# A change to a kernel

A Trainium2 kernel in raw Bass. Each change is traced through the code before it is run; then its result is given, and at the end why.

## The inputs

From the reference program:

~~~python
D_MODEL = 1024
BATCH = 1
SEQ = 128
DEPTH = 2
DEC_BATCH = 1
DEC_SEQ = 256
PAST_LEN = 128
GRID_W = 64
CHUNK = 128
QBLOCK = 128
WINDOW = 128
ROPE_THETA = 10000.0
EPS = 1e-6
NEG_INF = -1e30
A_WIDTH = 512
A_GROUPS = 4
A_GDIM = A_WIDTH // A_GROUPS
B_HEADS = 8
B_KV_HEADS = 2
B_GROUP = B_HEADS // B_KV_HEADS
B_HEAD_DIM = 64
B_WIDTH = B_HEADS * B_HEAD_DIM
B_SCALE = B_HEAD_DIM ** -0.5
EVEN_IN = 2 * A_WIDTH + B_WIDTH + 2 * B_KV_HEADS * B_HEAD_DIM
EVEN_SPLIT = (A_WIDTH, 2 * A_WIDTH, 2 * A_WIDTH + B_WIDTH, 2 * A_WIDTH + B_WIDTH + B_KV_HEADS * B_HEAD_DIM)
C_HEADS = 16
C_Q_LORA = 384
C_KV_LORA = 256
C_NOPE = 64
C_ROPE = 32
C_QK = C_NOPE + C_ROPE
C_V = 64
C_SCALE = C_QK ** -0.5
ODD_IN = C_Q_LORA + C_KV_LORA + C_ROPE
N_GROUPS = 4
EXPERTS_PER_GROUP = 8
N_EXPERTS = N_GROUPS * EXPERTS_PER_GROUP
TOP_K = 2
D_EXPERT = 256
kernel_name = "hybrid_diffusion_prefix_trunk_step"
f32 = jnp.float32
~~~

The reference program's inputs, by name, type and shape:

~~~text
x_prompt: float32 [1, 128, 1024]
x_sample: float32 [1, 256, 1024]
cache_l0_k: float32 [1, 128, 2, 64]
cache_l0_v: float32 [1, 128, 2, 64]
cache_l1_ckv: float32 [1, 128, 256]
cache_l1_kpe: float32 [1, 128, 32]
c: float32 [1, 1024]
c_ctx: float32 [1024]
l0_g_norm1: float32 [1024]
l0_g_norm2: float32 [1024]
l0_w_ada: float32 [1024, 6144]
l0_b_ada: float32 [6144]
l0_w_in: float32 [1024, 1792]
l0_g_vnorm: float32 [512]
l0_w_s: float32 [4, 128, 128]
l0_b_s: float32 [4, 128]
l0_g_q: float32 [64]
l0_g_k: float32 [64]
l0_sink: float32 [8]
l0_w_o: float32 [1024, 1024]
l0_w_rg: float32 [1024, 4]
l0_b_rg: float32 [4]
l0_w_re: float32 [1024, 32]
l0_b_re: float32 [32]
l0_w1: float32 [32, 1024, 256]
l0_w3: float32 [32, 1024, 256]
l0_w2: float32 [32, 256, 1024]
l1_g_norm1: float32 [1024]
l1_g_norm2: float32 [1024]
l1_w_ada: float32 [1024, 6144]
l1_b_ada: float32 [6144]
l1_w_in: float32 [1024, 672]
l1_g_qa: float32 [384]
l1_w_uq: float32 [384, 1536]
l1_g_kva: float32 [256]
l1_w_ukv: float32 [256, 2048]
l1_g_q: float32 [96]
l1_g_k: float32 [96]
l1_w_o: float32 [1024, 1024]
l1_w_rg: float32 [1024, 4]
l1_b_rg: float32 [4]
l1_w_re: float32 [1024, 32]
l1_b_re: float32 [32]
l1_w1: float32 [32, 1024, 256]
l1_w3: float32 [32, 1024, 256]
l1_w2: float32 [32, 256, 1024]
~~~

## The kernel

This version passes the check below. Parts that the changes do not touch are left out, as marked.

~~~python
import math
from contextlib import ExitStack
import numpy as np
import concourse.bass as bass
from concourse import mybir
P = 128
D = 1024
KD = D // P
NT = 3
N_LAYERS = 2
EPS = 1e-6
NEG = -1e30
# ... lines 13 to 20 left out
QK = 96
# ... lines 22 to 28 left out
NE = NG * EPG
# ... lines 30 to 34 left out
RING = 12
SLOT = 2048
# ... lines 37 to 77 left out
SEMS = """cond_in early_in late_in ov_turns_sp ov_turns_act filled fill_done v_out cache_in ring_full0 ring_full1 ring_full2 ring_full3 ring_full4 ring_full5
# ... lines 79 to 82 left out
 att_in_psum att_ready catT_in_psum catT_act catT_dve y_in_psum x_updated
 z1_in_psum z1_sums z1_roots cqkv_ready cqkvT_in_psum cqkvT_ready l1_out prep_in_psum prep_squares
 prep_sums prep_roots prep_ready prepT_in_psum prepT_act prepT_dve
 logits_in_psum gexp_in gexp_out eexp_in eexp_out picks_ready rank_in_psum nover_ready
# ... lines 87 to 93 stand in the diff
    ALU, ACT, AX = mybir.AluOpType, mybir.ActivationFunctionType, mybir.AxisListType.X
    ctx = ExitStack()
    with ctx:
        S = {name: ctx.enter_context(nc.semaphore(name)) for name in SEMS}
# ... lines 98 to 100 left out
        ring = sb("ring", RING, SLOT)
        x = sb("x_tiles", NT, D)
        AB = sb("scale_shift", 4 * D)
        G = sb("gate_rows", 2, D)
# ... lines 105 to 122 left out
        ss = sb("sums_of_squares", 64)
        st = sb("softmax_stats", 4, 16)
        W = sb("scratch", 10 * D)
        tabi = sb("pair_index", N_LAYERS, 6, dt=i32)
        ovi = sb("overflow_blocks", N_LAYERS, 16, dt=i32)
        gates = sb("gates", NT, 2)
        ps = ctx.enter_context(nc.psum_tensor("psum", [P, 8, 512], f32))
        ident = con[:, C_ID:C_ID + P]
        iota = con[:, C_IOTA:C_IOTA + 64]
        def view(tile, at, *shape):
            n = math.prod(shape)
            v = tile[:, at:at + n]
            if len(shape) == 1:
                return v
            names = "abc"[:len(shape)]
            return v.rearrange(f"p ({' '.join(names)}) -> p {' '.join(names)}",
                               **dict(zip(names[1:], shape[1:])))
        def over(ap, axis, shape):
            return ap.unsqueeze(axis).to_broadcast(shape)
        hT = view(W, 0, NT, KD, P)
        h3 = view(W, 3 * D, NT, D)
        cat0 = view(W, 3 * D, NT, D)
# ... lines 145 to 163 left out
        cat1 = view(W, 8192, 2, D)
        cqn = view(AB, 0, NT, Q_LORA)
        ckvn = view(AB, NT * Q_LORA, NT, KV_LORA)
        kw = view(AB, 0, HALF, QK)
        sq1 = view(AB, 768, HALF, QK)
# ... lines 169 to 186 stand in the diff
        def cond_of(t):
            return 0 if t == 0 else 1
        MIX0 = [(t, i) for t in range(NT) for i in range(4)]
        SWEEPS = [(s, hb, t) for s in range(2) for hb in range(2) for t in ((0,), (1, 2))[s]]
# ... lines 191 to 203 left out
        def bc_source(n):
            l, v, c, hf = n // 24, n % 24 // 4, n % 4 // 2, n % 2
            chunk = 2 * v + hf
            return l, chunk // 4, 32 * (chunk % 4), c, hf
        def bc_target(n):
            v, c, hf = n % 24 // 4, n % 4 // 2, n % 2
            if v % 3 == 2:
                return G[:, c, hf * 512:(hf + 1) * 512]
# ... lines 212 to 218 stand in the diff
            def free(unit):
                last = unit - RING
                if last >= U_MOE[0] and last < U_WIN1:
                    e, n = divmod(last - U_MOE[0], 3)
                    sp.wait_ge(S["up_done" if n < 2 else "down_done"], e + 1)
                elif last >= 0:
                    sp.wait_ge(S["units_used"], used(last))
            def load(unit, dst_floats, src, dims=None):
                slot = unit % RING
                free(unit)
                dst = ring[:, slot, 0:dst_floats]
                if dims:
                    dst = dst.rearrange("p (k n) -> p k n", k=dims)
                sp.dma_start(dst, src).then_inc(ring_full[slot], 16)
# ... lines 233 to 240 left out
            def load_expert(l, e, u, n):
                slot = 3 * u + n
                w = A[f"l{l}_{('w1', 'w3', 'w2')[n]}"]
                if n < 2:
                    src = w[bass.ds(e, 1)].rearrange("e (p k) f -> p (e k f)", k=KD)
                    dst = ring[:, slot, :]
                else:
                    src = w[bass.ds(e, 1)].rearrange("e (k p) d -> p (e k) d", p=P)
                    dst = ring[:, slot, :].rearrange("p (k d) -> p k d", k=2)
                sp.dma_start(dst, src).then_inc(ring_full[slot], 16)
            def load_experts(l):
# ... lines 252 to 255 left out
                with sp.Fori(1, NE // 4) as i:
                    for u in range(4):
                        for n in range(3):
                            sp.wait_ge(S["up_done" if n < 2 else "down_done"], i * 4 + (l * NE + u - 3))
                            load_expert(l, i * 4 + u, u, n)
# ... lines 261 to 281 stand in the diff
                           (cT[:, 1, :], A["c"].rearrange("a (p k) -> p (a k)", p=P)))
            for dst, src in early_loads:
                sp.dma_start(dst, src).then_inc(S["cond_in"], 16)
# ... lines 285 to 296 left out
            overflow(0)
# ... lines 298 to 303 stand in the diff
                load(U_UKV + k, SLOT, A["l1_w_ukv"][k * P:(k + 1) * P, :])
# ... lines 305 to 308 left out
        def _(pe):
# ... lines 310 to 324 left out
            def broadcasts(first, count):
                for n in range(first, first + count):
# ... lines 327 to 345 stand in the diff
            def scores(l, b):
# ... lines 347 to 377 left out
            def weighted_values(l, b):
# ... lines 379 to 382 left out
                if gb >= 1:
                    pe.wait_ge(S["att_ready"], gb)
                pT = (pT0, pT1)[l]
                tiles = 1 if t == 0 else 3
# ... lines 387 to 396 left out
            def attention(l, todo, between=None):
                scores(l, todo[0])
                for n, b in enumerate(todo):
# ... lines 400 to 403 left out
                    transpose_probs(l, b)
# ... lines 405 to 421 stand in the diff
                    if t in (0, 1, 2) and k % 2 == 0:
# ... lines 423 to 429 stand in the diff
                    if release and k % 2:
                        last.then_inc(S["units_used"], 1)
                if not release:
                    last.then_inc(S["y_in_psum"], 1)
# ... lines 434 to 446 left out
            def up(u, slot):
                par = u % 2
                mine = xT[:, u // 2, :, par * SLOTS:(par + 1) * SLOTS]
                for k in range(KD):
                    for n in range(2):
                        last = nc.tensor.matmul(ps[64 * n:64 * n + 64, 2 + par, 0:DE], mine[:, k, :],
                                                ring[:, slot + n, k * DE:(k + 1) * DE],
                                                start=k == 0, stop=k == KD - 1)
                return last
# ... lines 456 to 459 left out
            def down(par, slot):
                for k in range(2):
                    for n in range(2):
                        last = nc.tensor.matmul(ps[64 * n:64 * n + 64, 5 + par, :], hhT[:, par, k, :],
                                                ring[:, slot, k * D + n * 512:k * D + (n + 1) * 512],
                                                start=k == 0, stop=k == 1)
                return last
            def experts(l):
                base = l * NE
# ... lines 469 to 483 left out
                def rest(e):
                    pe.wait_ge(S["hh_ready"], e + (base + 1))
                    transpose_hh().then_inc(S["hhT_in_psum"], 1)
                pe.wait_ge(S["rows_ready"], base + 2)
# ... lines 488 to 503 left out
            def overflow(l):
                pe.wait_ge(S["route_ready"], l + 1)
                count = pe.value_load(ovi[0:1, l, 15:16], min_val=0, max_val=OVER)
                with pe.Fori(0, OVER) as b:
                    with pe.If(b < count):
                        pe.wait_ge(S[f"ov_rows{l}"], b + 1)
# ... lines 510 to 531 stand in the diff
                for t in range(NT):
# ... lines 533 to 553 left out
            for g in range(A_GROUPS):
                last = nc.tensor.transpose(ps[:, 6, g * P:(g + 1) * P], ws[:, g, :], ident)
# ... lines 556 to 562 stand in the diff
                    arrived(unit)
# ... lines 564 to 579 left out
            pe.wait_ge(S["bc_ready"], 12)
# ... lines 581 to 590 left out
            for t in range(NT):
# ... lines 592 to 596 left out
                for i in range(5):
                    out = ps[:, 2 * t, i * P:(i + 1) * P] if i < 4 else ps[:, 2 * t + 1, 0:P]
                    last = nc.tensor.transpose(out, qk[:, i * P:(i + 1) * P], ident)
                last.then_inc(S["qkT_in_psum"], 1)
            pe.wait_ge(S["qkT_ready"], 3)
# ... lines 602 to 617 stand in the diff
                    for n, (c0, c1) in enumerate(((0, Q_LORA), (Q_LORA, ODD_IN))):
                        last = nc.tensor.matmul(ps[:, 2 * t + n, 0:c1 - c0], hT[:, t, k, :],
                                                ring[:, (U_WIN1 + u) % RING, c * ODD_IN + c0:c * ODD_IN + c1],
# ... lines 621 to 626 left out
            for t in (3, 0, 1, 2):
# ... lines 628 to 631 left out
                for k in range(2):
                    src = ckvc if t == 3 else ckvn[:, t, :]
# ... lines 634 to 636 left out
            def expand(n, prep):
                kind, s, hb, t, j = prep
                base = 2 * (n % 2)
# ... lines 640 to 667 left out
            pe.wait_ge(S["bc_ready"], 36)
            for sweep, preps in enumerate(PREPS):
# ... lines 670 to 677 left out
                attention(1, batches(1, sweep))
# ... lines 679 to 687 stand in the diff
        @block.scalar
        def _(act):
            chain = [0]
            def link(ins):
                chain[0] += 1
                ins.then_inc(S["act_chain"], 1)
                act.wait_ge(S["act_chain"], chain[0])
            def spread(vec, n):
                return vec.rearrange("(a n) -> a n", a=1).to_broadcast([P, n])
            def early(dst, src):
                act.dma_start(dst, src).then_inc(S["early_in"], 16)
            def late(dst, src):
                act.dma_start(dst, src).then_inc(S["late_in"], 16)
# ... lines 701 to 729 left out
            act.wait_ge(S["cond_in"], 32)
# ... lines 731 to 756 stand in the diff
                nc.scalar.copy(kT0[:, 0 if t == 0 else t + 1, :], ps[:, 2 * t + 1, 0:P]).then_inc(S["qkT_ready"], 1)
            def exps(l, b):
# ... lines 759 to 768 left out
                for hd in range(2):
                    last = nc.scalar.activation(probs[:, par, hd, 0:nk], ps[:, 2 * par + hd, 0:nk], ACT.Exp,
                                                bias=st[:, gb % 4, 4 + hd:5 + hd], scale=scale,
                                                accum_out=st[:, gb % 4, 10 + hd:11 + hd])
                last.then_inc(S["probs_ready"], 1)
            def evac_pT(l, b):
# ... lines 775 to 780 left out
                if t == 0:
                    nc.scalar.copy(pT[:, par, 0, 0:P], ps[:, 4, 0:P]).then_inc(S["pT_act"], 1)
# ... lines 783 to 791 left out
            def evac_cat(n):
# ... lines 793 to 800 stand in the diff
                    act.wait_ge(S["up_done"], e + (base + 1))
                    nc.scalar.activation(silu, ps[0:64, 2 + u % 2, 0:DE], ACT.Silu).then_inc(S["silu_ready"], 1)
                def evac_hh(e, u):
                    act.wait_ge(S["hhT_in_psum"], e + (base + 1))
# ... lines 805 to 807 left out
                def store(e, u, i):
                    par = u % 2
                    act.wait_ge(S["down_done"], e + (base + 1))
                    act.wait_ge(S[f"y_out{par}"], i * 64 + 32 * (base // 2 + u // 2 + 1))
                    nc.scalar.copy(ysb[:, par, :], ps[:, 5 + par, :]).then_inc(S["y_evac"], 1)
                    act.wait_ge(S["y_evac"], e + (base + 3))
# ... lines 814 to 829 left out
            def overflow(l):
# ... lines 831 to 834 left out
                with act.Fori(0, OVER) as b:
                    with act.If(b < count):
# ... lines 837 to 841 left out
                        act.wait_ge(S[f"ov_y{l}"], b + 1)
                        nc.scalar.copy(ysb[:, 0, :], ps[:, 5, :]).then_inc(S[f"ov_evac{l}"], 1)
                        act.wait_ge(S[f"ov_evac{l}"], b + 1)
# ... lines 845 to 848 left out
                        act.sem_inc(S["ov_turns_act"], 1)
                    act.end_ifs()
                act.sem_inc(S["moe_done_gather"], 1)
            def router(l):
                act.wait_ge(S["gexp_in"], l + 1)
                nc.scalar.activation(view(W, RB + 450, 12), view(W, RB + 450, 12), ACT.Exp).then_inc(S["gexp_out"], 1)
                act.wait_ge(S["eexp_in"], l + 1)
                nc.scalar.activation(view(W, RB + 470, 3), view(W, RB + 470, 3), ACT.Exp).then_inc(S["eexp_out"], 1)
            broadcasts(0, 8)
            act.wait_ge(S["late_in"], LATE * 16)
            rms(0)
            act.wait_ge(S["ws_in_psum"], 1)
            nc.scalar.copy(wsT[:, :, :], ps[:, 6, :].rearrange("p (g t) -> p g t", g=A_GROUPS))\
# ... lines 862 to 868 stand in the diff
                    .then_inc(S["v_in"], 1)
# ... lines 870 to 873 left out
            nc.scalar.activation(ss[:, 36:39], ss[:, 32:35], ACT.Sqrt, bias=eps[:, :]).then_inc(S["var_roots"], 1)
            act.wait_ge(S["units_used"], used(U_WIN_QK + 3))
            for t in range(NT):
# ... lines 877 to 882 left out
                if t == 0:
                    act.wait_ge(S["z_act_done"], 1)
                    act.dma_start(O[3].rearrange("a s h d -> (a s) (h d)"), v0[:, 0, :]).then_inc(S["v_out"], 16)
                act.wait_ge(S["sums_ready"], t + 1)
                nc.scalar.activation(ss[:, 20:30], ss[:, 8:18], ACT.Sqrt, bias=eps[:, :]).then_inc(S["roots_ready"], 1)
                if t == 0:
                    broadcasts(8, 4)
                if t:
# ... lines 891 to 910 stand in the diff
                else:
                    act.wait_ge(S["units_used"], used(U_WIN1 + 2))
                link(nc.scalar.activation(junk[:, 0:Q_LORA], ps[:, 2 * t, 0:Q_LORA], ACT.Square,
                                          scale=Q_LORA ** -0.5, accum_out=ss[:, t:t + 1]))
# ... lines 915 to 922 left out
            act.dma_start(O[5].rearrange("a s d -> (a s) d"), kpe[:, 0, :]).then_inc(S["v_out"], 16)
            nc.scalar.activation(ss[:, 8:14], ss[:, 0:6], ACT.Sqrt, bias=eps[:, :]).then_inc(S["z1_roots"], 1)
# ... lines 925 to 932 left out
            def square_prep(n, prep):
                kind, s, hb, t, j = prep
                base = 2 * (n % 2)
# ... lines 936 to 954 left out
            def evac_prep(n, prep):
                kind, s, hb, t, j = prep
                act.wait_ge(S["prepT_in_psum"], n + 1)
                src = ps[0:QK, 4 + 2 * (n % 2), :].rearrange("p (h q) -> p h q", h=4)
                dst = kT1[0:QK, 0:4, j, :] if kind == "kv" else qT1[0:QK, 0:4, :]
                nc.scalar.copy(dst, src).then_inc(S["prepT_act"], 1)
            for sweep, preps in enumerate(PREPS):
# ... lines 962 to 967 left out
                attention(1, batches(1, sweep))
# ... lines 969 to 978 stand in the diff
            overflow(1)
            act.wait_ge(S["x_updated"], 12)
# ... lines 981 to 986 left out
        def _(dve):
            V = nc.vector
            chain = [0]
            def link(ins):
                chain[0] += 1
                ins.then_inc(S["dve_chain"], 1)
                dve.wait_ge(S["dve_chain"], chain[0])
            def modulation(l, r):
                dve.wait_ge(S["units_used"], used(U_ADA[l][r] + KD - 1))
                row = m[:, l, r, :]
                if r == 1:
                    V.tensor_tensor(row, ps[:, 7, :], row, ALU.add).then_inc(S["m_ready"], 1)
                    return
                link(V.tensor_tensor(row, ps[:, 7, :], row, ALU.add))
# ... lines 1001 to 1031 stand in the diff
                for n in range(2):
                    link(V.tensor_tensor(tmps[:, :, n::2], xs[:, :, 1 - n::2],
# ... lines 1034 to 1069 left out
            def normalize(l, b):
# ... lines 1071 to 1078 left out
                if l == 0:
                    dst = cat0[:, t, 512:1024].rearrange("p (v i d) -> p v i d", v=2, i=4)[:, :, i, :]
                else:
                    sweep = (gb - len(MIX0)) // 4
                    at = SWEEPS[sweep][1] * 512 + i * P
                    dst = cat1[:, max(t - 1, 0), at:at + P].rearrange("p (v d) -> p v d", v=2)
                V.tensor_tensor(dst, ps[:, 6, 0:P].rearrange("p (v d) -> p v d", v=2), r, ALU.mult)\
                    .then_inc(S["att_ready"], 1)
            def attention(l, todo):
                maxima(l, todo[0])
                for n, b in enumerate(todo):
                    if n + 1 < len(todo):
                        maxima(l, todo[n + 1])
                    evac_pT(l, b)
# ... lines 1093 to 1113 stand in the diff
                dve.wait_ge(S["x_updated"], x_after(n))
            def first_max(src, pri, key, top, mask, n):
                link(V.tensor_reduce(top, src, AX, ALU.max))
                link(V.tensor_tensor(key, src, over(top, 2, [P, NT, n]), ALU.is_equal))
# ... lines 1118 to 1120 left out
            def router(l):
# ... lines 1122 to 1154 left out
                obe = new(OVER)
# ... lines 1156 to 1162 stand in the diff
                V.tensor_tensor(gexp, lgg, over(top[0], 2, [P, NT, NG]), ALU.subtract).then_inc(S["gexp_in"], 1)
# ... lines 1164 to 1179 left out
                V.tensor_tensor(picks, pick2[0], pick2[1], ALU.add).then_inc(S["picks_ready"], 1)
# ... lines 1181 to 1218 left out
                for k in range(2):
                    dst = slotm if k == 0 else hit
# ... lines 1221 to 1239 left out
            def experts(l):
                base = l * NE
# ... lines 1242 to 1265 left out
            def overflow(l):
# ... lines 1267 to 1269 left out
                with dve.Fori(0, OVER) as b:
                    with dve.If(b < count):
                        one_hot(0, bass.ds(b + NE, 1), S[f"ov_rows{l}"])
                        dve.wait_ge(S[f"ov_gathered{l}"], b + 1)
                        V.tensor_copy(xT[:, 0, :, 0:SLOTS], ps[:, 0, :].rearrange("p (k s) -> p k s", k=KD))\
# ... lines 1275 to 1293 stand in the diff
            V.memset(eps[:, :], EPS)
            V.memset(ones[:, :], 1.0).then_inc(S["tiles_cleared"], 1)
            def mixed():
                for t in range(NT):
                    dve.wait_ge(S["mixed_in_psum"], t + 1)
                    for g in range(A_GROUPS):
                        part = slice(g * P, (g + 1) * P)
                        last = V.scalar_tensor_tensor(out=cat0[:, t, part], in0=ps[:, 6, part],
                                                      scalar=bsT[:, g:g + 1], in1=ua[:, t, part],
                                                      op0=ALU.add, op1=ALU.mult)
                    last.then_inc(S["a_ready"], 1)
# ... lines 1305 to 1312 stand in the diff
                link(V.bn_aggr(ss[:, 46 + 2 * t:48 + 2 * t], ss[:, 40:46]))
            V.tensor_copy(ss[:, 32:35], ss[:, 47:53:2]).then_inc(S["var_ready"], 1)
            dve.wait_ge(S["var_roots"], 1)
            link(V.reciprocal(ss[:, 60:63], ss[:, 36:39]))
# ... lines 1317 to 1351 left out
            for n, b in enumerate(todo):
# ... lines 1353 to 1356 left out
                    normalize(0, todo[n - 1])
# ... lines 1358 to 1374 stand in the diff
                V.scalar_tensor_tensor(out=cqn[:, t, :], in0=ps[:, 2 * t, 0:Q_LORA], scalar=ss[:, 16 + t:17 + t],
# ... lines 1376 to 1379 left out
            def prep(n, p):
                kind, s, hb, t, j = p
                base = 2 * (n % 2)
# ... lines 1383 to 1416 left out
            def evac_prep(n, p):
                kind, s, hb, t, j = p
                dve.wait_ge(S["prepT_in_psum"], n + 1)
                src = ps[0:QK, 5 + 2 * (n % 2), :].rearrange("p (h q) -> p h q", h=4)
                dst = kT1[0:QK, 4:8, j, :] if kind == "kv" else qT1[0:QK, 4:8, :]
                V.tensor_copy(dst, src).then_inc(S["prepT_dve"], 1)
            for sweep, preps in enumerate(PREPS):
# ... lines 1424 to 1426 left out
                    if n:
                        evac_prep(at + n - 1, preps[n - 1])
# ... lines 1429 to 1449 stand in the diff
                pool.dma_start(Y[NE * SLOTS + n:NE * SLOTS + n + count, :], x[0:count, 0, :])\
                    .then_inc(S["filled"], 16)
            pool.wait_ge(S["filled"], 16 * (-(-OVER * SLOTS // P)))
            pool.sem_inc(S["fill_done"], 1)
            for l in range(N_LAYERS):
# ... lines 1455 to 1461 left out
                pool.wait_ge(S["moe_done_gather"], l + 1)
# ... lines 1463 to 1471 stand in the diff
def x_after(n):
    return n + 1 if n < 3 else n + 4
EARLY = 1 + N_LAYERS * 8
# ... lines 1475 to 1490 left out
~~~

## The check

Each version is built for the chip and then run in the instruction-level simulator with its race detector on. The run must end, and the outputs must be finite and agree with the reference within bounds. A version can fail by a data race, a semaphore race, a deadlock, NaN or inf, wrong values, a read of memory that it has not written, or a refusal by the build. The simulator fills memory that was never written with NaN and refuses most reads of bytes that still belong to an earlier tile.

## Change 1, to the kernel above

~~~diff
--- before.py
+++ after.py
@@ -87,7 +87,7 @@
  ofs_in_psum route_ready rows_ready gathered xT_ready silu_ready hh_ready hhT_in_psum
  hhT_ready y_evac y_out0 y_out1 moe_done_gather pair_rows0 pair_rows1 pair_rows2 pair_rows3 pair_rows4
  pair_rows5 pair_read out_done act_chain dve_chain
- ov_w0 ov_w1 ov_rows0 ov_rows1 ov_gathered0 ov_gathered1 ov_xT0 ov_xT1 ov_h0 ov_h1 ov_silu0 ov_silu1
+ ov_free0 ov_free1 ov_w0 ov_w1 ov_rows0 ov_rows1 ov_gathered0 ov_gathered1 ov_xT0 ov_xT1 ov_h0 ov_h1 ov_silu0 ov_silu1
  ov_hh0 ov_hh1 ov_hhT0 ov_hhT1 ov_hhTs0 ov_hhTs1 ov_y0 ov_y1 ov_evac0 ov_evac1 ov_out0 ov_out1""".split()
 def trunk(nc, A, O, Y):
     f32, i32 = mybir.dt.float32, mybir.dt.int32
@@ -169,18 +169,21 @@
         rt1 = view(AB, 3072, HALF, ROPE)
         probs1 = view(AB, 0, 2, 2, 384)
         pT1 = view(AB, 1536, 2, 3, 256)
-        tmp = view(AB, 1024, D)
-        catT = view(AB, 2048, 2, KD, P)
+        def catT_of(n):
+            return view(AB, 0, KD, P) if n == 3 else view(W, 6144 + n % 2 * D, KD, P)
         junk = view(W, 9216, D)
+        def tmp_of(n):
+            at = 8192 if n < 3 else 5120
+            return view(AB, 1024, D) if n == 3 else view(W, at, D)
         hp = view(W, 0, NT, KD, P)
-        hmod = view(W, 3072, D)
-        h2T = view(W, 4096, 2, KD, P)
+        h2T = view(W, 3072, 2, KD, P)
         rows = view(W, 3072, 2, NT, 2 * SLOTS)
         silu = W[64:128, 4480:4736]
         hh = W[:, 4736:4992]
         hhT = view(W, 5120, 2, 2, SLOTS)
         ysb = view(W, 5376, 2, 512)
-        pair = view(W, 0, 4, D)
+        def pair(t, k):
+            return ring[:, 6 + t, k * D:(k + 1) * D]
         slotm = view(W, 6400, NT, NB)
         RB = 6400 + NT * NB
         xT = view(W, 6656, 2, KD, 2 * SLOTS)
@@ -212,7 +215,9 @@
             at = ((1 - v % 3) * 2 + c) * D + hf * 512
             return AB[:, at:at + 512]
         def bc_bank(n):
-            return 6 if n % 12 >= 8 else n % 4
+            if n % 24 in range(8, 12):
+                return 6
+            return 2 + n % 2 if n % 24 in range(12, 20) else n % 4
         block = ctx.enter_context(nc.Block())
         @block.sync
         def _(sp):
@@ -261,21 +266,21 @@
             def overflow(l):
                 sp.wait_ge(S["route_ready"], l + 1)
                 count = sp.value_load(ovi[0:1, l, 15:16], min_val=0, max_val=OVER)
-                sp.wait_ge(S["up_done"], (l + 1) * NE - 3)
-                sp.wait_ge(S["down_done"], (l + 1) * NE - 3)
+                sp.wait_ge(S["up_done"], (l + 1) * NE - 2)
+                sp.wait_ge(S["down_done"], (l + 1) * NE - 2)
                 with sp.Fori(0, OVER) as b:
                     with sp.If(b < count):
+                        sp.wait_ge(S[f"ov_free{l}"], b + 1)
                         e = sp.value_load(ovi[0:1, l, bass.ds(b, 1)], min_val=0, max_val=NE - 1)
                         for n, name in enumerate(("w1", "w3", "w2")):
                             w = A[f"l{l}_{name}"]
                             if n < 2:
                                 src = w[bass.ds(e, 1)].rearrange("e (p k) f -> p (e k f)", k=KD)
-                                dst = ring[:, n, :]
+                                dst = ring[:, 3 + n, :]
                             else:
                                 src = w[bass.ds(e, 1)].rearrange("e (k p) d -> p (e k) d", p=P)
-                                dst = ring[:, n, :].rearrange("p (k d) -> p k d", k=2)
+                                dst = ring[:, 3 + n, :].rearrange("p (k d) -> p k d", k=2)
                             sp.dma_start(dst, src).then_inc(S[f"ov_w{l}"], 16)
-                        sp.wait_ge(S[f"ov_evac{l}"], b + 1)
                         sp.sem_inc(S["ov_turns_sp"], 1)
                     sp.end_ifs()
             early_loads = ((cT[:, 0, :], A["c_ctx"].rearrange("(p k) -> p k", p=P)),
@@ -298,6 +303,8 @@
             for n, (k0, k1) in enumerate(((0, 3), (3, 6), (6, 8))):
                 load(U_WIN1 + n, (k1 - k0) * ODD_IN,
                      A["l1_w_in"][k0 * P:k1 * P, :].rearrange("(k p) n -> p k n", p=P), k1 - k0)
+            sp.wait_ge(S["moe_done_gather"], 1)
+            sp.wait_ge(S["x_updated"], 6)
             for k in range(3):
                 load(U_UQ + k, C_HEADS * QK, A["l1_w_uq"][k * P:(k + 1) * P, :])
             for k in range(2):
@@ -327,19 +334,19 @@
                     l, r, row, c, hf = bc_source(n)
                     pe.wait_ge(S["m_ready"], 3 * l + r + 1)
                     bank = bc_bank(n)
-                    if n >= 4:
-                        pe.wait_ge(S["bc_ready"], n if bank == 6 else n - 3)
+                    before = [i for i in range(n) if bc_bank(i) == bank]
+                    if before:
+                        pe.wait_ge(S["bc_ready"], before[-1] + 1)
                     nc.tensor.matmul(ps[:, bank, :], con[row:row + 32, C_SEL + c * P:C_SEL + (c + 1) * P],
                                      m[row:row + 32, l, r, :], start=True, stop=True)\
                         .then_inc(S["bc_in_psum"], 1)
-            def transpose_h(stage, src, permuted=False):
+            def transpose_h(stage, src, t):
                 pe.wait_ge(S["bc_ready"], 12 * stage + 8)
-                for t in range(NT):
-                    pe.wait_ge(S["h_ready"], 3 * stage + t + 1)
-                    for k in range(KD):
-                        chunk = src[:, t, k, :] if permuted else src[:, t, k * P:(k + 1) * P]
-                        last = nc.tensor.transpose(ps[:, 2 * t + k // 4, k % 4 * P:(k % 4 + 1) * P], chunk, ident)
-                    last.then_inc(S["hT_in_psum"], 1)
+                pe.wait_ge(S["h_ready"], 3 * stage + t + 1)
+                for k in range(KD):
+                    chunk = src[:, t, k, :] if stage % 2 else src[:, t, k * P:(k + 1) * P]
+                    last = nc.tensor.transpose(ps[:, 2 * t + k // 4, k % 4 * P:(k % 4 + 1) * P], chunk, ident)
+                last.then_inc(S["hT_in_psum"], 1)
             def wait_hT(stage, tiles=NT):
                 pe.wait_ge(S["hT_act"], 3 * stage + tiles)
                 pe.wait_ge(S["hT_dve"], 3 * stage + tiles)
@@ -405,17 +412,19 @@
                     if n:
                         weighted_values(l, todo[n - 1])
                 weighted_values(l, todo[-1])
-            def out_projection(l, n, t, src, release):
+            def out_projection(l, n, t, src, release, rows=(0, 0)):
                 base = 2 * (n % 2)
+                catT = catT_of(n)
                 pe.wait_ge(S["att_ready"], att_count(l, t))
                 if n == 1:
                     pe.wait_ge(S["m_ready"], 6)
                 for k in range(KD):
-                    last = nc.tensor.transpose(ps[:, base + k // 4, k % 4 * P:(k % 4 + 1) * P],
+                    last = nc.tensor.transpose(ps[:, k // 4, k % 4 * P:(k % 4 + 1) * P],
                                                src[:, k * P:(k + 1) * P], ident)
                     if n == 4 and k == 0:
                         last.then_inc(S["units_used"], 5)
                 last.then_inc(S["catT_in_psum"], 1)
+                broadcasts(*rows)
                 pe.wait_ge(S["catT_act"], n + 1)
                 pe.wait_ge(S["catT_dve"], n + 1)
                 for k in range(KD):
@@ -423,7 +432,7 @@
                         arrived(U_WO[l] + k // 2)
                     for hf in range(2):
                         last = nc.tensor.matmul(ps[:, 4 + base + hf, :],
-                                                catT[:, n % 2, k, :],
+                                                catT[:, k, :],
                                                 ring[:, (U_WO[l] + k // 2) % RING,
                                                      k % 2 * D + hf * 512:k % 2 * D + (hf + 1) * 512],
                                                 start=k == 0, stop=k == KD - 1)
@@ -510,22 +519,27 @@
                         gather_one().then_inc(S[f"ov_gathered{l}"], 1)
                         pe.wait_ge(S[f"ov_xT{l}"], b + 1)
                         pe.wait_ge(S[f"ov_w{l}"], b * 48 + 48)
-                        up(0, 0).then_inc(S[f"ov_h{l}"], 1)
+                        up(0, 3).then_inc(S[f"ov_h{l}"], 1)
                         pe.wait_ge(S[f"ov_hh{l}"], b + 1)
                         transpose_hh().then_inc(S[f"ov_hhT{l}"], 1)
                         pe.wait_ge(S[f"ov_hhTs{l}"], b + 1)
-                        down(0, 2).then_inc(S[f"ov_y{l}"], 1)
+                        down(0, 5).then_inc(S[f"ov_y{l}"], 1)
                     pe.end_ifs()
             def router(l):
-                for t in range(NT):
+                def logits(t):
                     wait_hT(2 * l + 1, t + 1)
                     for k in range(KD):
                         last = nc.tensor.matmul(ps[:, 6, t * 36:(t + 1) * 36], h2T[:, t % 2, k, :],
                                                 wr[:, l, k, :], start=k == 0, stop=k == KD - 1)
                     last.then_inc(S["logits_in_psum"], 1)
-                pe.wait_ge(S["gexp_in"], l + 1)
-                broadcasts(24 * l + 20, 4)
-                pe.wait_ge(S["bc_ready"], 24 * l + 24)
+                transpose_h(2 * l + 1, hp, 0)
+                transpose_h(2 * l + 1, hp, 1)
+                logits(0)
+                logits(1)
+                transpose_h(2 * l + 1, hp, 2)
+                logits(2)
+                broadcasts(24 * l + 20, 12 if l == 0 else 4)
+                pe.wait_ge(S["bc_ready"], 32 if l == 0 else 48)
                 pe.wait_ge(S["picks_ready"], l + 1)
                 picks = view(W, RB, NT, NE)
                 tri = con[:, C_TRI:C_TRI + P]
@@ -556,7 +570,8 @@
             last.then_inc(S["ws_in_psum"], 1)
             pe.wait_ge(S["ws_ready"], 1)
             nc.tensor.transpose(ps[:, 6, 0:P], kc[:, :], ident).then_inc(S["kc_in_psum"], 1)
-            transpose_h(0, h3)
+            for t in range(NT):
+                transpose_h(0, h3, t)
             def project0(first, width, columns, signal):
                 for k in range(KD):
                     unit = first + k // 2
@@ -602,16 +617,13 @@
             pe.wait_ge(S["a_ready"], 3)
             attention(0, batches(0), lambda n: [ada_unit(1, 2 * n), ada_unit(1, 2 * n + 1)])
             for t in range(NT):
-                out_projection(0, t, t, cat0[:, t, :], t == 2)
-            broadcasts(12, 8)
-            transpose_h(1, hp, True)
+                out_projection(0, t, t, cat0[:, t, :], t == 2, ((12, 4), (16, 4), (0, 0))[t])
             router(0)
             experts(0)
             overflow(0)
-            broadcasts(24, 8)
-            transpose_h(2, h3)
-            for t in range(NT):
-                wait_hT(2)
+            for t in range(NT):
+                transpose_h(2, h3, t)
+                wait_hT(2, t + 1)
                 for k in range(KD):
                     u, c = divmod(k, 3)
                     arrived(U_WIN1 + u)
@@ -679,9 +691,7 @@
                 if sweep == 1:
                     out_projection(1, 3, 0, cat1[:, 0, :], False)
             for t in (1, 2):
-                out_projection(1, 3 + t, t, cat1[:, t - 1, :], t == 2)
-            broadcasts(36, 8)
-            transpose_h(3, hp, True)
+                out_projection(1, 3 + t, t, cat1[:, t - 1, :], t == 2, (32 + 4 * t, 4))
             router(1)
             experts(1)
             overflow(1)
@@ -731,26 +741,30 @@
             act.wait_ge(S["tiles_cleared"], 2)
             nc.scalar.activation(scT[:, :, 0:2], cT[:, :, :].rearrange("p c k -> p k c"), ACT.Silu)\
                 .then_inc(S["cond_ready"], 1)
-            def rms(stage):
-                for t in range(NT):
+            def rms(stage, tiles=range(NT)):
+                for t in tiles:
                     if stage:
                         act.wait_ge(S["x_updated"], 3 * stage + t - 2)
-                    link(nc.scalar.activation(junk[:, :], x[:, t, :], ACT.Square, accum_out=ss[:, t:t + 1]))
+                    squares = view(W, t * D, D) if stage % 2 else h3[:, t, :]
+                    link(nc.scalar.activation(squares, x[:, t, :], ACT.Square, accum_out=ss[:, t:t + 1]))
                     nc.scalar.activation(ss[:, 4 + t:5 + t], ss[:, t:t + 1], ACT.Sqrt, bias=eps[:, :],
                                          scale=1.0 / D).then_inc(S["rms_ready"], 1)
             def broadcasts(first, count):
                 for n in range(first, first + count):
-                    if n in (12, 20, 24, 32, 36, 44):
+                    if n in (20, 32, 44):
                         act.wait_ge(S["x_updated"], n // 12 * 3)
+                    elif n == 24:
+                        act.wait_ge(S["h_ready"], 6)
+                    elif n in (12, 36):
+                        act.wait_ge(S["att_ready"], len(MIX0) if n == 12 else len(MIX0) + 4 * len(SWEEPS))
                     act.wait_ge(S["bc_in_psum"], n + 1)
                     nc.scalar.copy(bc_target(n), ps[:, bc_bank(n), :]).then_inc(S["bc_ready"], 1)
-            def evac_h(stage, dst, dbuf):
-                for t in range(NT):
-                    act.wait_ge(S["hT_in_psum"], 3 * stage + t + 1)
-                    if dbuf and t == 2:
-                        act.wait_ge(S["logits_in_psum"], 3 * (stage // 2) + 1)
-                    nc.scalar.copy(dst[:, t % 2 if dbuf else t, 0:4, :],
-                                   ps[:, 2 * t, :].rearrange("p (k q) -> p k q", k=4)).then_inc(S["hT_act"], 1)
+            def evac_h(stage, dst, t):
+                act.wait_ge(S["hT_in_psum"], 3 * stage + t + 1)
+                if stage % 2 and t == 2:
+                    act.wait_ge(S["logits_in_psum"], 3 * (stage // 2) + 1)
+                nc.scalar.copy(dst[:, t % 2 if stage % 2 else t, 0:4, :],
+                               ps[:, 2 * t, :].rearrange("p (k q) -> p k q", k=4)).then_inc(S["hT_act"], 1)
             def evac_qkT(t):
                 act.wait_ge(S["qkT_in_psum"], t + 1)
                 nc.scalar.copy(qT0[:, t, :, :], ps[:, 2 * t, :].rearrange("p (i q) -> p i q", i=4))
@@ -793,8 +807,8 @@
                 act.wait_ge(S["catT_in_psum"], n + 1)
                 if n >= 2:
                     act.wait_ge(S["x_updated"], x_after(n - 2))
-                nc.scalar.copy(catT[:, n % 2, 0:4, :],
-                               ps[:, 2 * (n % 2), :].rearrange("p (k q) -> p k q", k=4)).then_inc(S["catT_act"], 1)
+                nc.scalar.copy(catT_of(n)[:, 0:4, :],
+                               ps[:, 0, :].rearrange("p (k q) -> p k q", k=4)).then_inc(S["catT_act"], 1)
             def experts(l):
                 base = l * NE
                 def gate(e, u):
@@ -862,7 +876,8 @@
                 .then_inc(S["ws_ready"], 1)
             act.wait_ge(S["kc_in_psum"], 1)
             nc.scalar.copy(kT0[:, 1, :], ps[:, 6, 0:P]).then_inc(S["kc_ready"], 1)
-            evac_h(0, hT, False)
+            for t in range(NT):
+                evac_h(0, hT, t)
             act.wait_ge(S["units_used"], used(U_WIN_UV + 3))
             for t in range(NT):
                 nc.scalar.activation(va[:, t, :], ps[:, 2 * t + 1, :], ACT.Gelu_apprx_tanh)\
@@ -891,20 +906,26 @@
                     evac_qkT(t - 1)
             evac_qkT(2)
             attention(0, batches(0))
-            for n in range(NT):
-                evac_cat(n)
-            rms(1)
-            broadcasts(12, 8)
-            evac_h(1, h2T, True)
+            evac_cat(0)
+            broadcasts(12, 4)
+            evac_cat(1)
+            broadcasts(16, 4)
+            rms(1, (0,))
+            evac_cat(2)
+            rms(1, (1,))
+            evac_h(1, h2T, 0)
+            rms(1, (2,))
+            evac_h(1, h2T, 1)
+            evac_h(1, h2T, 2)
             broadcasts(20, 4)
             router(0)
             experts(0)
             overflow(0)
-            rms(2)
             act.dma_start(ckvc[:, :], A["cache_l1_ckv"].rearrange("a s d -> (a s) d")).then_inc(S["cache_in"], 16)
             act.dma_start(kpe[:, 3, :], A["cache_l1_kpe"].rearrange("a s d -> (a s) d")).then_inc(S["cache_in"], 16)
-            broadcasts(24, 8)
-            evac_h(2, hT, False)
+            for t in range(NT):
+                rms(2, (t,))
+                evac_h(2, hT, t)
             for t in range(NT):
                 if t < 2:
                     act.wait_ge(S["z1_in_psum"], t + 1)
@@ -969,10 +990,14 @@
                 if sweep == 1:
                     evac_cat(3)
             evac_cat(4)
+            broadcasts(36, 4)
             evac_cat(5)
-            rms(3)
-            broadcasts(36, 8)
-            evac_h(3, h2T, True)
+            broadcasts(40, 4)
+            rms(3, (0, 1))
+            evac_h(3, h2T, 0)
+            rms(3, (2,))
+            evac_h(3, h2T, 1)
+            evac_h(3, h2T, 2)
             broadcasts(44, 4)
             router(1)
             experts(1)
@@ -1001,31 +1026,29 @@
                 half = slice(64, 128) if r == 0 else slice(0, 64)
                 V.scalar_tensor_tensor(out=m[half, l, r, :], in0=m[half, l, r, :], scalar=1.0,
                                        in1=gn[half, l, :], op0=ALU.add, op1=ALU.mult).then_inc(S["m_ready"], 1)
-            def norm(stage):
+            def norm(stage, t):
                 l, second = divmod(stage, 2)
                 dve.wait_ge(S["bc_ready"], 24 * l + 12 * second + 8)
-                for t in range(NT):
-                    dve.wait_ge(S["rms_ready"], 3 * stage + t + 1)
-                    link(V.reciprocal(ss[:, 8 + t:9 + t], ss[:, 4 + t:5 + t]))
-                    c = cond_of(t)
-                    a, b = AB[:, c * D:(c + 1) * D], AB[:, (2 + c) * D:(3 + c) * D]
-                    mid = hmod[:, :] if second else h3[:, t, :]
-                    link(V.scalar_tensor_tensor(out=mid, in0=x[:, t, :], scalar=ss[:, 8 + t:9 + t], in1=a,
-                                                op0=ALU.mult, op1=ALU.mult))
-                    if second:
-                        V.tensor_tensor(hp[:, t, :, :].rearrange("p k q -> p q k"),
-                                        mid.rearrange("p (q k) -> p q k", k=KD),
-                                        b.rearrange("p (q k) -> p q k", k=KD), ALU.add).then_inc(S["h_ready"], 1)
-                        dve.wait_ge(S["h_ready"], 3 * stage + t + 1)
-                    else:
-                        V.tensor_tensor(mid, mid, b, ALU.add).then_inc(S["h_ready"], 1)
-            def evac_h(stage, dst, dbuf):
-                for t in range(NT):
-                    dve.wait_ge(S["hT_in_psum"], 3 * stage + t + 1)
-                    if dbuf and t == 2:
-                        dve.wait_ge(S["logits_in_psum"], 3 * (stage // 2) + 1)
-                    V.tensor_copy(dst[:, t % 2 if dbuf else t, 4:8, :],
-                                  ps[:, 2 * t + 1, :].rearrange("p (k q) -> p k q", k=4)).then_inc(S["hT_dve"], 1)
+                dve.wait_ge(S["rms_ready"], 3 * stage + t + 1)
+                link(V.reciprocal(ss[:, 8 + t:9 + t], ss[:, 4 + t:5 + t]))
+                c = cond_of(t)
+                a, b = AB[:, c * D:(c + 1) * D], AB[:, (2 + c) * D:(3 + c) * D]
+                mid = tmp_of(4 * l) if second else h3[:, t, :]
+                link(V.scalar_tensor_tensor(out=mid, in0=x[:, t, :], scalar=ss[:, 8 + t:9 + t], in1=a,
+                                            op0=ALU.mult, op1=ALU.mult))
+                if second:
+                    V.tensor_tensor(hp[:, t, :, :].rearrange("p k q -> p q k"),
+                                    mid.rearrange("p (q k) -> p q k", k=KD),
+                                    b.rearrange("p (q k) -> p q k", k=KD), ALU.add).then_inc(S["h_ready"], 1)
+                    dve.wait_ge(S["h_ready"], 3 * stage + t + 1)
+                else:
+                    V.tensor_tensor(mid, mid, b, ALU.add).then_inc(S["h_ready"], 1)
+            def evac_h(stage, dst, t):
+                dve.wait_ge(S["hT_in_psum"], 3 * stage + t + 1)
+                if stage % 2 and t == 2:
+                    dve.wait_ge(S["logits_in_psum"], 3 * (stage // 2) + 1)
+                V.tensor_copy(dst[:, t % 2 if stage % 2 else t, 4:8, :],
+                              ps[:, 2 * t + 1, :].rearrange("p (k q) -> p k q", k=4)).then_inc(S["hT_dve"], 1)
             def rope(xs, tmps, col, rot, heads):
                 cos = over(con[:, col:col + rot], 1, [P, heads, rot])
                 sin = con[:, col + rot:col + 2 * rot]
@@ -1093,21 +1116,25 @@
                     if n:
                         normalize(l, todo[n - 1])
                 normalize(l, todo[-1])
+            def evac_cat(n):
+                dve.wait_ge(S["catT_in_psum"], n + 1)
+                if n >= 2:
+                    dve.wait_ge(S["x_updated"], x_after(n - 2))
+                if n == 5:
+                    dve.wait_ge(S["v_out"], 32)
+                V.tensor_copy(catT_of(n)[:, 4:8, :],
+                              ps[:, 1, :].rearrange("p (k q) -> p k q", k=4)).then_inc(S["catT_dve"], 1)
             def residual(n, t, last_of_layer):
                 if n == 0:
                     dve.wait_ge(S["fill_done"], 1)
-                dve.wait_ge(S["catT_in_psum"], n + 1)
-                if n >= 2:
-                    dve.wait_ge(S["x_updated"], x_after(n - 2))
-                V.tensor_copy(catT[:, n % 2, 4:8, :],
-                              ps[:, 2 * (n % 2) + 1, :].rearrange("p (k q) -> p k q", k=4))\
-                    .then_inc(S["catT_dve"], 1)
+                    dve.wait_ge(S["v_out"], 16)
                 if last_of_layer is None:
                     dve.wait_ge(S["y_in_psum"], (1, 2, None, 3, 4)[n])
                 else:
                     dve.wait_ge(S["units_used"], used(U_WO[last_of_layer] + 3))
                 dve.wait_ge(S["bc_ready"], 24 * (n // 3) + 12)
                 base = 4 + 2 * (n % 2)
+                tmp = tmp_of(n)
                 link(V.tensor_tensor(tmp, ps[:, base:base + 2, :].rearrange("p b n -> p (b n)"),
                                      G[:, cond_of(t), :], ALU.mult))
                 V.tensor_tensor(x[:, t, :], x[:, t, :], tmp, ALU.add).then_inc(S["x_updated"], 1)
@@ -1156,7 +1183,6 @@
                 assert at[0] <= 10 * D
                 lgg, lge = lg[:, :, 0:NG], lg[:, :, NG:]
                 dve.wait_ge(S["logits_in_psum"], 3 * (l + 1))
-                dve.wait_ge(S["v_out"], 16 * (l + 1))
                 link(V.tensor_tensor(lg, ps[:, 6, 0:NT * 36].rearrange("p (t n) -> p t n", t=NT),
                                      over(br[:, l, :], 1, [P, NT, NG + NE]), ALU.add))
                 first_max(lgg, con[:, C_PRI4:C_PRI4 + NG], key[:, :, 0:NG], top[0], gmask, NG)
@@ -1275,19 +1301,20 @@
                             .then_inc(S[f"ov_xT{l}"], 1)
                         dve.wait_ge(S[f"ov_silu{l}"], b + 1)
                         V.tensor_tensor(hh[64:128, :], silu, ps[64:128, 2, 0:DE], ALU.mult).then_inc(S[f"ov_hh{l}"], 1)
+                        dve.wait_ge(S[f"ov_y{l}"], b + 1)
+                        dve.sem_inc(S[f"ov_free{l}"], 1)
                     dve.end_ifs()
-            def combine(l):
-                for t in range(NT):
-                    for k in range(2):
-                        dve.wait_ge(S[f"pair_rows{2 * t + k}"], 16 * (l + 1))
-                    p0, p1 = pair[:, 2 * (t % 2), :], pair[:, 2 * (t % 2) + 1, :]
-                    link(V.tensor_scalar(p0, p0, gates[:, t, 0:1], None, ALU.mult))
-                    link(V.scalar_tensor_tensor(out=p0, in0=p1, scalar=gates[:, t, 1:2], in1=p0,
-                                                op0=ALU.mult, op1=ALU.add))
-                    dve.wait_ge(S["bc_ready"], 24 * (l + 1))
-                    link(V.tensor_tensor(p0, p0, G[:, cond_of(t), :], ALU.mult))
-                    V.tensor_tensor(x[:, t, :], x[:, t, :], p0, ALU.add).then_inc(S["x_updated"], 1)
-                dve.wait_ge(S["x_updated"], 6 * (l + 1))
+            def combine(l, t):
+                for k in range(2):
+                    dve.wait_ge(S[f"pair_rows{2 * t + k}"], 16 * (l + 1))
+                p0, p1 = pair(t, 0), pair(t, 1)
+                link(V.tensor_scalar(p0, p0, gates[:, t, 0:1], None, ALU.mult))
+                link(V.scalar_tensor_tensor(out=p0, in0=p1, scalar=gates[:, t, 1:2], in1=p0,
+                                            op0=ALU.mult, op1=ALU.add))
+                dve.wait_ge(S["bc_ready"], 24 * (l + 1))
+                link(V.tensor_tensor(p0, p0, G[:, cond_of(t), :], ALU.mult))
+                V.tensor_tensor(x[:, t, :], x[:, t, :], p0, ALU.add).then_inc(S["x_updated"], 1)
+                dve.wait_ge(S["x_updated"], 6 * l + 4 + t)
             V.memset(m[:, :, :, :], 0.0)
             V.memset(gn[:, :, :], 0.0).then_inc(S["tiles_cleared"], 1)
             V.memset(scT[:, :, :], 0.0)
@@ -1305,8 +1332,10 @@
             dve.wait_ge(S["early_in"], EARLY * 16)
             modulation(0, 0)
             dve.wait_ge(S["late_in"], LATE * 16)
-            norm(0)
-            evac_h(0, hT, False)
+            for t in range(NT):
+                norm(0, t)
+            for t in range(NT):
+                evac_h(0, hT, t)
             for t in range(NT):
                 dve.wait_ge(S["v_in"], t + 1)
                 link(V.bn_stats(ss[:, 40:46], va[:, t, :]))
@@ -1358,17 +1387,27 @@
                 if n % 4 == 3:
                     modulation(1, n // 4)
             normalize(0, todo[-1])
-            for t in range(NT):
-                residual(t, t, 0 if t == 2 else None)
-            norm(1)
-            evac_h(1, h2T, True)
+            evac_cat(0)
+            residual(0, 0, None)
+            evac_cat(1)
+            norm(1, 0)
+            residual(1, 1, None)
+            evac_cat(2)
+            norm(1, 1)
+            residual(2, 2, 0)
+            norm(1, 2)
+            for t in range(NT):
+                evac_h(1, h2T, t)
             router(0)
             dve.wait_ge(S["route_ready"], 1)
             experts(0)
             overflow(0)
-            combine(0)
-            norm(2)
-            evac_h(2, hT, False)
+            combine(0, 0)
+            for t in range(NT):
+                norm(2, t)
+                evac_h(2, hT, t)
+                if t + 1 < NT:
+                    combine(0, t + 1)
             dve.wait_ge(S["z1_roots"], 1)
             link(V.reciprocal(ss[:, 16:22], ss[:, 8:14]))
             for t in range(NT):
@@ -1429,21 +1468,30 @@
                 evac_prep(at + len(preps) - 1, preps[-1])
                 attention(1, batches(1, sweep))
                 if sweep == 1:
+                    evac_cat(3)
                     residual(3, 0, None)
+            evac_cat(4)
             residual(4, 1, None)
+            evac_cat(5)
+            norm(3, 0)
+            norm(3, 1)
             residual(5, 2, 1)
-            norm(3)
-            evac_h(3, h2T, True)
+            norm(3, 2)
+            for t in range(NT):
+                evac_h(3, h2T, t)
             router(1)
             dve.wait_ge(S["route_ready"], 2)
             experts(1)
             overflow(1)
-            combine(1)
+            for t in range(NT):
+                combine(1, t)
         @block.gpsimd
         def _(pool):
             pool.sem_inc(S["y_evac"], 2)
             for par in range(2):
                 pool.sem_inc(S[f"y_out{par}"], 32)
+            for l in range(N_LAYERS):
+                pool.sem_inc(S[f"ov_free{l}"], 1)
             pool.wait_ge(S["gelu_done"], 1)
             for n in range(0, OVER * SLOTS, P):
                 count = min(P, OVER * SLOTS - n)
@@ -1463,9 +1511,7 @@
                 pool.wait_ge(S["gathered"], (l + 1) * NE)
                 for t in range(NT):
                     for k in range(2):
-                        if t == 2:
-                            pool.wait_ge(S["x_updated"], 6 * l + 4)
-                        dst = pair[:, 2 * (t % 2) + k, :]
+                        dst = pair(t, k)
                         idx = bass.IndirectOffsetOnAxis(tabi[:, l, 3 * k + t:3 * k + t + 1], 0)
                         done = S[f"pair_rows{2 * t + k}"]
                         pool.indirect_dma_start(dst, None, Y[:, :], idx).then_inc(done, 16)
~~~

### Trace

1. The hunks, in the diff's order.
- SEMS: adds `ov_free0`, `ov_free1`.
- Views: `catT` and `tmp` become functions of n over W and AB. `hmod` goes, `h2T` moves to W 3072, and `pair` moves to ring slots 6 to 8.
- `bc_bank`: n%24 in 8..11 gives bank 6, 12..19 gives banks 2 and 3, the rest give n%4.
- SP: overflow weights move to slots 3 to 5, the thresholds become NE-2, and `ov_free` replaces the `ov_evac` wait. The `U_UQ` loads wait for `moe_done_gather` 1 and `x_updated` 6.
- PE: a new bank wait in `broadcasts`, per-tile `transpose_h`, `rows` in `out_projection`, transposes always in banks 0 and 1, and a router with `broadcasts(24 * l + 20, 12 if l == 0 else 4)`.
- ACT: per-tile `rms` and `evac_h`, squares in W or h3, new gates in `broadcasts`, and a new call order.
- DVE: per-tile `norm`, `evac_h` and `combine`, a split-off `evac_cat`, moved `v_out` waits, and an `ov_free` increment.
- Pool: initial `ov_free` increments, and the gather drops its wait on `x_updated`.

2. Views in layer 0. `catT_of(0)` is W 6144..7167, `catT_of(1)` is W 7168..8191, and `tmp_of(0..2)` is W 8192..9215. cat0 is W 3072..6143, so none of the three overlap it. h2T slots 0 and 1 are W 3072..5119, which is cat0 tiles 0 and 1. Is a tile still being read when h2T overwrites it? `transpose_h(1, hp, 0)` follows all three `out_projection` calls on PE, and `evac_h` waits for `hT_in_psum` 4, so those transposes are done. The position of v0 is left out, so its overlap with W 6144 cannot be tested.

3. Scratch reuse on DVE. `norm(1, 0)` writes `tmp_of(0)` after `residual(0)` reads it with its final add, which `residual` follows with `dve.wait_ge(S["x_updated"], x_after(n))`. `dve.wait_ge(S["rms_ready"], 4)` covers this too: ACT's `rms(1, (0,))` waits for `x_updated` 1, which that add increments. In the other direction, `dve.wait_ge(S["h_ready"], ...)` follows the add that reads mid. Squares at W t*D are overwritten by hp only after `rms_ready`.

4. PSUM in `out_projection`. n = 0 transposes into banks 0,1 and outputs to 4,5. n = 1 uses 0,1 and 6,7. n = 2 uses 0,1 and 4,5. Can n = 1 transpose over unread bank 0? PE has already waited for `catT_act` 1 and `catT_dve` 1. Bank 6 was read by `normalize`, and `catT_dve` 2 comes after every normalize on DVE. Banks 4,5 for n = 2 are protected by `catT_dve` 3, which follows the linked read in `residual(0)`.

5. Rows 12..19. PE issues 12..15 in n = 0 and 16..19 in n = 1. For n = 14, `before[-1]` is 12, so the wait is `bc_ready` 13. For n = 16 it is 14, so 15. ACT runs `evac_cat(0)`, `broadcasts(12, 4)`, `evac_cat(1)`, `broadcasts(16, 4)`, which matches PE's order. The first row waits for `att_ready` 12 on ACT, which all normalizes supply. `bc_ready` reaches 20.

6. Does the new interleaving hang before the router? DVE runs `evac_cat(0)`, `residual(0)` (y 1), `evac_cat(1)`, `norm(1, 0)` (bc 20, rms 4), `residual(1)` (y 2), `evac_cat(2)`, `norm(1, 1)`, `residual(2)`, `norm(1, 2)`. ACT's `rms(1, (0,))` needs `x_updated` 1, `evac_cat(2)` needs `catT_in_psum` 3, and `rms(1, (1,))` needs `x_updated` 2. Each is supplied earlier. ACT `evac_h(1, h2T, 0)` needs `hT_in_psum` 4, and PE gives it after `h_ready` 4. `rms(1, (2,))` then lets `norm(1, 2)` run.

7. Router start on PE: transposes for t = 0 into banks 0,1 and t = 1 into 2,3, `logits(0)`, `logits(1)`, the transpose for t = 2 into 4,5, `logits(2)`. The third evacuation overwrites slot 0 only after `logits_in_psum` 1, which `logits(0)` gives before PE needs that evacuation. Banks 4,5 were read by `residual(2)`, which precedes `h_ready` 6. `logits_in_psum` reaches 3.

8. Broadcast counts in the router. PE with l = 0 runs `broadcasts(20, 12)`, that is n = 20..31. ACT, after `evac_h(1, h2T, 2)`, has the context line `broadcasts(20, 4)`, that is n = 20..23, followed by `router(0)`, `experts(0)`, `overflow(0)`. The old ACT call `broadcasts(24, 8)` is removed and the new sequence has no call covering 24..31.

By hand: n = 20..23 use banks 0..3, ACT copies each, and `bc_ready` = 24. n = 24 goes to bank 0; `before[-1]` is 20, needing 21, which is met. n = 25..27 need 22..24, which are met. n = 28 goes to bank 0 again; `before[-1]` is 24, so PE waits for `bc_ready` 25.

9. Can anything give the 25th increment? The only line shown that adds to `bc_ready` is the copy in ACT's `broadcasts`. ACT's `router` is printed whole: two waits, two Exp activations and no broadcast. The left-out part of ACT `experts` is unchanged, and before the change 24..31 were served by the explicit call after `overflow(0)`, so a hidden call there would have copied those rows twice. The `elif n == 24` gate therefore has no call in this sequence that reaches it.

10. Do the other engines free PE? ACT performs the Exps when DVE gives `gexp_in` and `eexp_in`; DVE needs only `logits_in_psum` 3 to give those and `picks_ready`. The PE rank matmuls come after `pe.wait_ge(S["bc_ready"], 32 if l == 0 else 48)`, so `rank_in_psum` never comes and routing cannot complete. ACT's `experts(0)` starts with `act.wait_ge(S["up_done"], e + (base + 1))`, which needs PE's `experts`. PE waits for ACT's copy and ACT waits for PE's matmul: a cycle. Even without n = 28's wait, the wait for 32 would stop PE at 24.

11. Remaining places, briefly. `ov_free` starts at 1 from Pool and DVE adds one after `ov_y`, so turn b waits for b + 1; this is consistent. It protects slots 3 to 5 because `down(0, 5)` has finished. `pair(t, k)` is in ring slots 6 to 8, and the `U_UQ` loads wait for `x_updated` 6 on SP. Layer 1 uses 4 rows on both sides: PE `broadcasts(44, 4)`, ACT `broadcasts(44, 4)`. All of these lie at or beyond the point where PE is stuck, except Pool's initial `ov_free` increments and the builder-time shapes, which are legal slices.

12. Could a race be met first? `bc_bank` 6 for n = 8 now has no earlier user in `before`, so its wait vanishes. Bank 6's previous reader, ACT's kc copy, precedes `evac_h(0, ...)`, whose `hT_act` PE's projections need, so the read is ordered. The deciding fault is step 8: PE produces twelve rows where ACT takes four, on every schedule and regardless of data. The forecast is a hang in layer 0's router, with PE waiting for `bc_ready` 25.

Verdict before the run: it deadlocks (chance of passing: 3 in 100).

### Result

The version deadlocked.

~~~text
DeadlockException: Deadlock detected!
simulate(): machine quiescent with 23 timeline(s) still parked — deadlock:
  core 0 I-1350: parked on SemWait { wait: SyncWait { sync_type: semaphore, id: 130, ant_name: Some("bc_ready"), wait_mode: sem_ge_imm, wait_value: Some(25), wait_reg: None }, receive_overhead_ns: 29 }
  core 0 I-3598: parked on SemWait { wait: SyncWait { sync_type: semaphore, id: 122, ant_name: Some("up_done"), wait_mode: sem_ge_imm, wait_value: Some(1), wait_reg: None }, receive_overhead_ns: 8 }
  core 0 I-4912: parked on SemWait { wait: SyncWait { sync_type: semaphore, id: 186, ant_name: Some("rank_in_psum"), wait_mode: sem_ge_imm, wait_value: Some(1), wait_reg: None }, receive_overhead_ns: 7 }
[cut]
~~~

## Trying a fix

Step 8 found it: `bc_ready` 25 is PE's wait before row 28, because PE issues twelve rows and ACT copies four. `up_done` 1 and `rank_in_psum` 1 are the waits downstream. The message is cut. ACT can copy rows 20 to 31 before `router(0)`; shrinking PE's count would undo the prefetch.

~~~diff
--- before.py
+++ after.py
@@ -918,5 +918,5 @@
             evac_h(1, h2T, 1)
             evac_h(1, h2T, 2)
-            broadcasts(20, 4)
+            broadcasts(20, 12)
             router(0)
             experts(0)
~~~

ACT raises `bc_ready` to 32, which meets PE's router wait, `norm(2, 0)` and `transpose_h(2, h3, 0)`. The gate at n = 24 waits for `h_ready` 6, so layer 0's scale and shift rows in AB have been read. Layer 1's counts match on both sides. The remaining risk is a fault that the hang hid: the new per-tile combine, the ring slots of `pair`, or scratch overlaps with views that are left out. Chance of passing: 82 in 100.

The patched version passed the check.

The run confirms that twelve copies on ACT end the hang; the patched version was not run on a chip. The patch cures the fault and keeps the early rows. It gives up having the router's Exps ahead of rows 24 to 31; a second call, `broadcasts(24, 8)` after ACT's `router(0)`, should keep that. The forecast's "Layer 1's counts match on both sides" rests, for rows 32 to 35, on left-out lines. No run tested the other hunks alone.

## Why change 1 failed

The rule comes from the code: each broadcast row needs one matmul on PE and one copy on the scalar engine, and the scalar engine must be able to reach each row's copy while PE is held at a wait that needs it. Before the change both took four rows at the router and eight after `overflow(0)`, so no wait lacked its copies. A chip would be harmed too: the Trainium skill's page on debugging hangs lists unsatisfiable semaphore waits as a cause of hangs.

The trace in hindsight. The forecast of a deadlock was right. Step 8 decided it, and step 10's cycle matches the parked waits.

Step 9 inferred from the old call order that no left-out line of the scalar engine's `experts` copies these rows; the results support that. Step 10's placing of the rank matmuls and step 12's clearing of row 8's lost bank 6 wait lean on left-out lines. The position of v0 in step 2 stayed open; the patched version keeps those views and passed the simulator, which says nothing of a chip.

To carry over. When a change moves, adds or removes calls of a producer or its consumer on different engines, list both engines' row ranges in call order. Check that each row that a wait needs is still copied, by a call that the consumer can reach while the producer is held at that wait.
